# A change to a kernel

A Trainium2 kernel in raw Bass. Each change is traced through the code before it is run; then its result is given, and at the end why.

## The inputs

From the reference program:

~~~python
D_MODEL = 1024
BATCH = 1
SEQ = 1024
DEPTH = 1
D_MIX = D_MODEL
D_SGU = D_MIX // 2
SGU_GROUPS = 4
SGU_GROUP_DIM = D_SGU // SGU_GROUPS
CHUNK = 128
N_HEADS = 8
HEAD_DIM = (D_MIX - D_SGU) // N_HEADS
N_KV_HEADS = 2
GQA_GROUP = N_HEADS // N_KV_HEADS
ROT_DIM = HEAD_DIM // 4
ROPE_THETA = 500000.0
IDX_HEADS = 8
IDX_DIM = 64
TOPK_MAX = 256
Q_BLOCK = 128
D_FF = 4 * D_MODEL
EPS = 1e-6
COL_SIZES = (D_SGU, D_SGU,
             N_HEADS * HEAD_DIM,
             N_KV_HEADS * HEAD_DIM,
             N_KV_HEADS * HEAD_DIM,
             IDX_HEADS * IDX_DIM,
             IDX_DIM,
             IDX_HEADS)
D_IN = sum(COL_SIZES)
_first_inputs = first_inputs
_narrow_inputs = first_inputs
RWKV_WIDTH = D_MODEL // 2
RWKV_HEAD = 64
RWKV_HEADS = RWKV_WIDTH // RWKV_HEAD
DECAY_LORA = 64
AAA_LORA = 64
GATE_LORA = 128
LNX_EPS = 64e-5
DECAY_SCALE = math.exp(-0.5)
SSM_WIDTH = D_MODEL // 2
SSM_GROUP = 16
SSM_GROUPS = SSM_WIDTH // SSM_GROUP
SSM_STATE = 64
def setup_inputs(seed=0):
    out = dict(first_inputs(seed))
    for name, value in second_inputs(seed + 1).items():
        if name != "x":
            out[name + "_2"] = value
    return out
def setup_inputs(seed=0):
    import zlib
    import numpy as np
    out = dict(_drawn_inputs(seed))
    spreads = {}
    factors = {}
    for name, (base, spread) in spreads.items():
        noise = np.random.default_rng([zlib.crc32(name.encode()), seed]).standard_normal(out[name].shape)
        drawn = base * np.exp(spread * noise) if base else spread * noise
        out[name] = __import__('jax').numpy.asarray(drawn.astype(out[name].dtype))
    for name, factor in factors.items():
        out[name] = (out[name] * factor).astype(out[name].dtype)
    return out
~~~

## The kernel

This version passes the check below. Parts that the changes do not touch are left out, as marked.

~~~python
from contextlib import ExitStack, nullcontext
import numpy as np
import concourse.bass as bass
from concourse import mybir
P = 128
S = 1024
D = 1024
HALF = 512
KT = D // P
NT = S // P
D_SGU = 512
HEADS = 8
HD = 64
TOPK = 256
# ... lines 15 to 61 left out
        self.sem = nc.alloc_semaphore(name) if ctx is None else ctx.enter_context(nc.semaphore(name))
# ... lines 63 to 67 left out
        self.sem, self.of, self.base, self.every = of.sem, of, base, every
    def at(self, count):
        return self.of.n + self.base + self.every * count
class Core:
    def __init__(self, nc, ctx, dram):
        self.nc, self.ctx, self.dram = nc, ctx, dram
        self.names, self.shared, self.passing = {}, {}, None
        self.ring_order, self.ring_turn = [], 0
        self.psum = ctx.enter_context(nc.psum_tensor("psum", [P, 8, HALF], F32))
# ... lines 77 to 99 left out
        self.dve_done = self.flag("dve_done")
        self.pool_done = self.flag("pool_done")
# ... lines 102 to 104 left out
    def sbuf(self, ctx, name, shape, dt=F32):
        n = self.names[name] = self.names.get(name, 0) + 1
        return ctx.enter_context(self.nc.sbuf_tensor(name if n == 1 else f"{name}_{n}", shape, dt))
# ... lines 108 to 116 left out
    def shared_flag(self, name):
        if name not in self.shared:
            self.shared[name] = Signal(self.nc, self.ctx, name)
        return self.shared[name]
# ... lines 121 to 125 left out
    def stay_busy(self, pe, bank, times):
        for _ in range(times):
            pe.matmul(self.psum[:, bank, 0:P], self.const("ident"), self.const("ident"), start=True, stop=True)
# ... lines 129 to 135 left out
    def const(self, name):
        at, n = CONST_AT[name]
        return self.consts[:, at:at + n]
class Chain:
    def __init__(self, eng, of):
        self.eng, self.of, self.n = eng, of, of.n
    def step(self, ins):
        ins.then_inc(self.of.sem, 1)
        self.n += 1
        return self.n
    def wait(self, n=None):
# ... lines 147 to 151 left out
    sem, value = chain
# ... lines 153 to 169 left out
def rms_norm(nc, K, ctx, src, tiles, out, gain, bias=None, add=None, size=None, eps="eps",
             side=None, store=None):
# ... lines 172 to 277 left out
def opening(nc, K, x, of, cos, sin, room, w_val):
    LATER = 2 * KT
    FIRST_BY_PE, ALTERNATE = KT + 1, 3
    psum = K.psum
    with ExitStack() as ctx:
# ... lines 283 to 285 left out
        part, row, sq = room[:, 0, :], room[0:1, 1, :], room[:, 2:4, :]
# ... lines 287 to 297 left out
        _, after = K.turn_of_ring()
# ... lines 299 to 308 left out
        with nc.Block(no_gpsimd_drain=True) as block:
# ... lines 310 to 368 left out
            def _(dve):
                c = Chain(dve, K.dve_done)
                def add_slab(i):
# ... lines 372 to 377 left out
                    else:
                        dve.wait_ge(slab_added.sem, i)
                        ins = dve.scalar_tensor_tensor(out=to, in0=w, scalar=silu_c[:, k:k + 1], in1=to,
# ... lines 381 to 387 left out
                c(dve.tensor_scalar(turns[:, P:2 * P], K.const("rope_swap"), 1.0, None, op0=ALU.mult, op1=ALU.add,
                                    accum_out=other_sign[:]))
# ... lines 390 to 419 left out
            def _(act):
# ... lines 421 to 438 left out
                act.wait_ge(K.dve_done.sem, at["angle"])
                act.activation(cos[:], sin[:], ACT.Abs).then_inc(K.act_done.sem, 1)
                act.wait_ge(K.act_done.sem, act0 + 2)
                act.activation(cos[:], cos[:], ACT.Sin, scale=-1.0, bias=quarter[:]).then_inc(K.act_done.sem, 1)
                act.activation(sin[:], sin[:], ACT.Sin).then_inc(K.act_done.sem, 1)
# ... lines 444 to 455 left out
SCORED = [7, 6, 5, 4, 3, 2]
SIGNED = 2
HALF_ULP = 2.0 ** -24 * (1 + 2.0 ** -20)
def score_at(b):
    return P * (b * (b + 1) // 2)
# ... lines 461 to 473 left out
def rotate_and_score(nc, K, x, parts, rot, cos, sin, packed, partner, score, val, w_idx, w_val, bits):
# ... lines 475 to 477 left out
    psum = K.psum
    used0, loaded0 = K.slab_used.n + RING, [f.n for f in K.slab_loaded]
    ahead, after = K.turn_of_ring()
# ... lines 481 to 485 left out
    with ExitStack() as ctx:
# ... lines 487 to 514 left out
        with nc.Block(no_gpsimd_drain=True) as block:
# ... lines 516 to 547 left out
            def _(pe):
# ... lines 549 to 562 left out
                pe.wait_ge(K.shared_flag("w_val_landed").sem, K.shared_flag("w_val_landed").n)
# ... lines 564 to 591 left out
            def _(act):
# ... lines 593 to 609 left out
                for t in range(N):
# ... lines 611 to 616 left out
                    act.activation(rot[:, t, :], two(2 * (t % 2)), ACT.Copy).then_inc(K.acc_free.sem, 1)
# ... lines 618 to 620 left out
            def _(pool):
# ... lines 622 to 629 left out
                def unpack(g):
                    pool.wait_ge(rotated, g + 1)
                    for n, t in enumerate(GROUPS[g]):
                        for h in range(2):
                            at = 2 * TURN * n + h * TURN
                            pool.dma_start(rot[h * HD:h * HD + TURN, t, :], packed[at:at + TURN, :]).then_inc(unpacked.sem, 16)
# ... lines 636 to 648 left out
                pool.memset(score[:, 0:score_at(2)], 0.0).then_inc(causal_done, 1)
# ... lines 650 to 654 left out
                pool.wait_ge(causal_done, 3 + len(SCORED))
            @block.vector
            def _(dve):
# ... lines 658 to 661 left out
                def rotate(g):
# ... lines 663 to 665 left out
                    dve.stream_shuffle(other[rows], packed[rows, :], PARTNER).then_inc(swapped, 1)
                    dve.wait_ge(swapped, g + 1)
                    dve.tensor_tensor(out=packed[rows, :], in0=packed[rows, :], in1=cos[rows, :], op=ALU.mult).then_inc(times_cos, 1)
                    dve.tensor_tensor(out=other[rows], in0=other[rows], in1=sin[rows, :], op=ALU.mult).then_inc(times_sin, 1)
                    dve.wait_ge(times_cos, g + 1)
                    dve.wait_ge(times_sin, g + 1)
                    dve.tensor_tensor(out=packed[rows, :], in0=packed[rows, :], in1=other[rows], op=ALU.subtract).then_inc(rotated, 1)
# ... lines 673 to 677 left out
                def add_mod(q):
# ... lines 679 to 689 left out
                    else:
                        dve.wait_ge(mod_added.sem, mod_added.n + q)
                        ins = dve.scalar_tensor_tensor(out=to, in0=slab, scalar=weight, in1=to, op0=ALU.mult,
                                                       op1=ALU.add)
                    ins.then_inc(mod_added.sem, 1)
                def add_head(i):
# ... lines 696 to 703 left out
                    else:
                        dve.wait_ge(score_added, i)
                        ins = dve.scalar_tensor_tensor(out=to, in0=relu(i), scalar=w, in1=to, op0=ALU.mult, op1=ALU.add)
# ... lines 707 to 736 left out
    K.tile_split.n += KT
    for t in range(N):
# ... lines 739 to 746 stand in the diff
    NARROW, FOLDS = TILES - 1, 3
    UNFOLDED = (0, 10, 11, 12, 13, 14, 15, 20, 21, 22, 26, 29)
    folded = [i for i in range(31) if i not in UNFOLDED]
    LEFT = (SCORED[NARROW] + 1) * P >> (FOLDS - 1)
    ours, theirs = slice(SIGNED, TILES), slice(0, SIGNED)
    slabs = 2 * RING
    ahead, after = K.turn_of_ring()
    assert ahead
    with ExitStack() as ctx:
# ... lines 756 to 762 left out
        power = K.sbuf(ctx, "minus_half", [P, 1])
        above = K.sbuf(ctx, "above", [P, 2, S], mybir.dt.uint8)
# ... lines 765 to 771 stand in the diff
        bias = K.sbuf(ctx, "b_spatial", [P, 4, P])
        ms = K.sbuf(ctx, "mean_squares", [P, NT, 4])
        marks = K.sbuf(ctx, "marks", [P, (SCORED[NARROW] + 1) * P])[:]
        partner = K.sbuf(ctx, "rot_partners", [P, S])
        mixed = [rot[:, 2 + m // 2, m % 2 * HALF:(m % 2 + 1) * HALF] for m in range(4)] * 2
        mixed[6:8] = [merged[:, 4, m * HALF:(m + 1) * HALF] for m in range(2)]
        gated_squares = [rot[:, o, :] for o in GATED_SQUARES]
        gated_squared = K.sq_ready
        scrap = mixed[0]
        used0, loaded0, load0 = K.slab_used.n, [f.n for f in K.slab_loaded], K.load_done.n
        pool0, pe0 = K.pool_done.n, K.pe_done.n
        mod_made = K.shared_flag("mod_added")
        (slab_rounded, slab_split, token_ready, token_gelued, gate_gelued, squared, mean_made, power_set, inverted, normed, mask_made,
         mix_ready, mix_biased, test_made, signs_counted, narrow_folded, rows_packed, rotated) = (K.flag(n).sem for n in (
# ... lines 786 to 791 left out
        with nc.Block(no_gpsimd_drain=True) as block:
            @block.sync
            def _(sp):
                sp.dma_start(w[:], K.dram["w_spatial"]).then_inc(K.load_done.sem, 16)
                sp.dma_start(bias[:], K.dram["b_spatial"].broadcast_to([P, 4, P])).then_inc(K.load_done.sem, 16)
                sp.wait_ge(K.shared_flag("rot_unpacked").sem, K.shared_flag("rot_unpacked").n)
                for n, t in enumerate(LAST_ROTATED):
                    for h in range(2):
                        at, of = (2 * n + h) * TURN, h * HD
                        sp.dma_start(packed[at:at + TURN, :], rot[of:of + TURN, t, :]).then_inc(rows_packed, 16)
# ... lines 802 to 810 left out
                for n, t in enumerate(LAST_ROTATED):
                    for h in range(2):
                        at = (2 * n + h) * TURN
                        sp.dma_start(rot[h * HD:h * HD + TURN, t, :], packed[at:at + TURN, :]).then_inc(unpacked.sem, 16)
            @block.tensor
            def _(pe):
# ... lines 817 to 855 left out
                def mix(g):
# ... lines 857 to 860 left out
                    for h in range(2):
                        for q in range(4):
# ... lines 863 to 868 stand in the diff
                for n in range(4):
                    for k in range(4):
# ... lines 871 to 882 left out
                mix(0)
                gate(2)
# ... lines 885 to 899 stand in the diff
                    act.wait_ge(K.slab_used.sem, used0 + RING + RING + t + 1)
                    act.wait_ge(K.pe_done.sem, pe0 + 1)
                    act.activation(zu[:, t, :], K.psum[:, 2 * t:2 * t + 2, :].rearrange("p b f -> p (b f)"),
                                   ACT.Gelu_apprx_tanh).then_inc(gate_gelued, 1)
                def square(n):
# ... lines 905 to 907 left out
                    for g in range(4):
                        ins = act.activation(scrap[:, g * P:(g + 1) * P], zv[:, n, g * P:(g + 1) * P], ACT.Square,
                                             accum_out=ms[:, n, g:g + 1])
# ... lines 911 to 924 left out
                def count_signs(i):
                    act.wait_ge(test_made, i + 1)
                    for j in range(SIGNED):
                        b = SCORED[j]
                        if i:
                            act.wait_ge(signs_counted, SIGNED * (i - 1) + j + 1)
# ... lines 931 to 942 stand in the diff
                        gelu(n)
                    if i in SQUARES:
                        square(SQUARES[i])
                    if i in ROUNDED:
# ... lines 947 to 955 stand in the diff
                    b, before = SCORED[NARROW], FOLDS * folded.index(i)
                    pool.wait_ge(test_made, i + 1)
                    pool.tensor_scalar(marks, score[:, score_at(b):score_at(b + 1)], test[:, NARROW:NARROW + 1].bitcast(F32),
                                       None, op0=ALU.is_ge).then_inc(narrow_folded, 1)
# ... lines 960 to 988 left out
                def rotate_last(part):
                    rows, other = packed[turned_rows, :], partner[turned_rows, :]
                    if part == 0:
                        pool.wait_ge(rows_packed, 6 * 16 * len(LAST_ROTATED))
                        ins = pool.tensor_tensor(out=rows, in0=rows, in1=cos[turned_rows, :], op=ALU.mult)
                    elif part == 1:
                        ins = pool.tensor_tensor(out=other, in0=other, in1=sin[turned_rows, :], op=ALU.mult)
                    else:
                        pool.wait_ge(rotated, 2)
                        ins = pool.tensor_tensor(out=rows, in0=rows, in1=other, op=ALU.subtract)
                    ins.then_inc(rotated, 1)
                def gated(m):
                    g, h = m // 2, m % 2
                    pool.wait_ge(mix_biased, m + 1)
                    pool.tensor_tensor(out=zu[:, g, h * HALF:(h + 1) * HALF], in0=mixed[m],
                                       in1=zu[:, g, h * HALF:(h + 1) * HALF], op=ALU.mult).then_inc(K.pool_done.sem, 1)
# ... lines 1005 to 1009 left out
                for i in range(31):
                    if i in folded:
                        fold_narrow(i)
                    else:
                        pool.wait_ge(test_made, i + 1)
# ... lines 1015 to 1022 left out
                    for n in SCALED.get(i, ()):
                        scale(n)
                    for t in REST.get(i, ()):
# ... lines 1026 to 1032 stand in the diff
            def _(dve):
                c = Chain(dve, K.dve_done)
                def add_bias(m):
                    g = m // 2
                    dve.wait_ge(mix_ready, m + 1)
                    if m in (4, 5):
                        dve.wait_ge(K.pool_done.sem, pool0 + m - 3)
                    dve.scalar_tensor_tensor(
# ... lines 1041 to 1043 left out
                        .then_inc(mix_biased, 1)
# ... lines 1045 to 1048 left out
                def count_above(j, limit, op=ALU.is_ge):
                    if counted[j % 2]:
                        c.wait(counted[j % 2])
                    counted[j % 2] = c.step(dve.tensor_scalar(
                        above[:, j % 2, 0:(SCORED[j] + 1) * P], keys(j), limit, None, op0=op, op1=ALU.add,
                        accum_out=count[:, j:j + 1]))
                    return counted[j % 2]
# ... lines 1056 to 1059 left out
                def count_folded(i):
                    dve.wait_ge(narrow_folded, FOLDS * (folded.index(i) + 1))
                    c.wait(counted[NARROW % 2])
                    counted[NARROW % 2] = c.step(dve.tensor_scalar(
                        above[:, NARROW % 2, 0:LEFT], marks[:, 0:LEFT], 1.0, None, op0=ALU.mult, op1=ALU.add,
                        accum_out=count[:, NARROW:NARROW + 1]))
# ... lines 1066 to 1075 left out
                def add_mod_bias():
# ... lines 1077 to 1081 left out
                    for first, gain in ((16, "g_post_mix"), (40, "g_post_ffn")):
                        ins = dve.tensor_tensor(out=K.mod[:, first:first + 8], in0=K.mod[:, first:first + 8],
# ... lines 1084 to 1106 left out
                c.wait(next_test(theirs, 30, tested))
                dve.sem_inc(test_made, 1)
                for i in range(31):
# ... lines 1110 to 1116 left out
                    taken = c.step(dve.scalar_tensor_tensor(out=take[:, ours], in0=count[:, ours], scalar=TOPK - 0.5,
                                                            in1=below[:, ours], op0=ALU.is_ge, op1=ALU.not_equal))
                    dve.wait_ge(signs_counted, SIGNED * (i + 1))
                    theirs_taken = c.step(dve.tensor_tensor(out=take[:, theirs], in0=count[:, theirs], in1=most[:],
                                                            op=ALU.is_le))
                    added = add_bit(ours, bit, taken)
                    theirs_added = add_bit(theirs, bit, theirs_taken)
                    if bit:
                        tested = next_test(ours, bit - 1, added)
                        next_test(theirs, bit - 1, theirs_added)
# ... lines 1127 to 1142 stand in the diff
    K.load_done.n += 32
    unpacked.n += 32 * len(LAST_ROTATED)
    K.pool_done.n += 6
    K.pe_done.n += 1
    K.sq_ready.n += len(GATED_SQUARES)
    mod_made.n += 1
# ... lines 1149 to 1155 stand in the diff
    steps = [(b, u) for b in order for u in range(HEADS)]
    pairs = len(steps) // 2
    EVICT, DIVIDE, SQUARE, MEAN, SCALE, STORE = 18, 19, 19, 20, 21, 23
    BY_TOKEN, TURN_Y, VALUES_FROM = 9, 11, 5
    banks = [(i, half) for i, (b, _) in enumerate(steps) for half in range(1 if b < 4 else 2)]
    bank_of = {step: n for n, step in enumerate(banks)}
    last_bank = [max(n for n, (of, _) in enumerate(banks) if of == i) for i in range(len(steps))]
# ... lines 1163 to 1170 left out
    with ExitStack() as ctx:
        logit = rot[:, 0:COPIES, :]
        above = K.sbuf(ctx, "above", [P, S], mybir.dt.uint8)
        equal, rank = K.sbuf(ctx, "equal", [P, S]), K.sbuf(ctx, "rank", [P, S])
        count, need = K.sbuf(ctx, "count", [P, 1]), K.sbuf(ctx, "ties_needed", [P, 1])
# ... lines 1176 to 1179 left out
        y = K.sbuf(ctx, "y_by_token", [P, 2, HEADS, HD])
        scrap = K.sbuf(ctx, "square_out", [P, HEADS * HD])
# ... lines 1182 to 1188 left out
             "y_turned", "y_stored", "power_set", "gated_gain_taken"))
        psum = K.psum
# ... lines 1191 to 1196 stand in the diff
                return psum[:, bank, 0:n]
            return psum[:, bank:bank + 2, :].rearrange("p b f -> p (b f)")[:, 0:n]
        def wait_copied(eng, n):
            eng.wait_ge(p_copied[copier(n)], copied_by[n])
        def turned_bank(n):
# ... lines 1202 to 1204 left out
            return (turned[:, (i // HEADS) % 2, k:k + width, u % 2, u // 2, :],
                    psum[:, TURNED + n % 2, 0:width * P].rearrange("p (k t) -> p k t", t=P))
        def copies_of(i, who):
# ... lines 1208 to 1216 stand in the diff
            if steps[i][0] < 4:
                return [LOGITS + i % 4]
# ... lines 1219 to 1223 left out
        def wait_turned(eng, n):
            i = banks[n][0]
            eng.wait_ge(p_turned, n + 1)
            if i >= 2 * HEADS:
                eng.wait_ge(pv_ready, i // HEADS - 1)
        with nc.Block(no_gpsimd_drain=True) as block:
            @block.gpsimd
            def _(pool):
                for h in range(2):
                    half = gated[:, 3, h * HALF:(h + 1) * HALF]
                    pool.tensor_tensor(out=half, in0=out[:, 0, h * HALF:(h + 1) * HALF], in1=half, op=ALU.mult) \
                        .then_inc(K.pool_done.sem, 1)
# ... lines 1236 to 1243 stand in the diff
                wait_ties(pool, 1)
                for t in range(4):
                    pool.wait_ge(gain_taken, t + 1)
                    pool.tensor_tensor(out=gated[:, t, :], in0=gated[:, t, :], in1=gated_root, op=ALU.mult) \
                        .then_inc(gated_normed.sem, 1)
# ... lines 1249 to 1254 left out
            def _(pe):
# ... lines 1256 to 1297 left out
                def by_token(a):
                    pe.wait_ge(y_evicted, a + 1)
                    for j in range(4):
                        mm = pe.transpose(psum[:, VALUES + a % 2, j * P:(j + 1) * P], y_t[:, a % 2, j * P:(j + 1) * P],
                                          K.const("ident"))
                    mm.then_inc(y_by_token, 1)
                def turn_y(a):
                    pe.wait_ge(y_scaled, a + 1)
                    flat = y[:, a % 2].rearrange("p h d -> p (h d)")
                    for j in range(4):
# ... lines 1308 to 1319 stand in the diff
                    if p < pairs:
                        logits(p)
                    if p < 4:
                        K.stay_busy(pe, LOGITS + 1, 3)
                    if 1 <= p <= pairs:
                        turn(2 * p - 2)
                    if p == VALUES_FROM:
                        pe.wait_ge(gated_rooted.sem, gated_rooted.n + 1)
                    if VALUES_FROM <= p <= pairs:
                        values((p - VALUES_FROM) // 4, (p - VALUES_FROM) % 4)
                    if p == pairs + 1:
                        for part in range(4):
# ... lines 1332 to 1339 stand in the diff
                        turn_y(a)
            @block.scalar
            def _(act):
                def exponentials(i):
                    b, u = steps[i]
                    a, n = i // HEADS, (b + 1) * P
# ... lines 1346 to 1348 left out
                    act.activation(logit[:, i % COPIES, 0:n], logit[:, i % COPIES, 0:n], ACT.Exp, scale=-1.0,
                                   bias=low[:, a % 2, u:u + 1], accum_out=total[:, a % SUMS, u:u + 1]) \
# ... lines 1351 to 1354 left out
                def mean_square(a):
# ... lines 1356 to 1358 left out
                    act.activation(scrap[:], y[:, a % 2].rearrange("p h d -> p (h d)"), ACT.Square,
                                   accum_out=ms[:, a % 2:a % 2 + 1]).then_inc(y_squared, 1)
                def log_gated():
                    act.wait_ge(gated_summed.sem, gated_summed.n + 1)
                    act.activation(gated_root, psum[:, GATED_SUM:GATED_SUM + 2, :].rearrange("p b f -> p (b f)"), ACT.Ln,
                                   scale=1.0 / D_SGU, bias=K.col("eps")).then_inc(gated_rooted.sem, 1)
                def root_gated():
                    act.wait_ge(gated_rooted.sem, gated_rooted.n + 1)
                    act.activation(gated_root, gated_root, ACT.Exp, scale=-0.5).then_inc(gated_rooted.sem, 1)
# ... lines 1368 to 1376 stand in the diff
                        root_gated()
                    for n in copies_of(i - 1, 0):
# ... lines 1379 to 1381 left out
                    for a in due(i, EVICT, HEADS):
                        evict(a)
                    for a in due(i, SQUARE, HEADS):
                        mean_square(a)
            @block.vector
            def _(dve):
# ... lines 1388 to 1393 stand in the diff
                    if part == 0:
                        c(dve.tensor_scalar(above[:, 0:n], s, found_j, None, op0=ALU.is_gt, op1=ALU.add,
                                            accum_out=count[:]))
                    if part == 1:
                        c(dve.tensor_scalar(same, s, found_j, AWAY, op0=ALU.not_equal, op1=ALU.mult))
                    if part == 2:
                        c(dve.tensor_scalar(need[:], count[:], -AWAY, AWAY * TOPK, op0=ALU.mult, op1=ALU.add))
                        c(dve.tensor_tensor_scan(at, away[:].broadcast_to([P, n]), same, 0.0, ALU.add, ALU.subtract))
                    if part == 3:
                        c(dve.scalar_tensor_tensor(out=same, in0=at, scalar=need[:], in1=same, op0=ALU.subtract,
                                                   op1=ALU.min))
# ... lines 1405 to 1417 stand in the diff
                                             in1=never[:, score_at(b):score_at(b + 1)], scale=-HD ** -0.5,
                                             scalar=3.0e38, op0=ALU.add, op1=ALU.min,
                                             accum_out=low[:, a % 2, u:u + 1]).then_inc(logits_masked, 1)
                def divide(a):
                    dve.wait_ge(exp_done, HEADS * (a + 1))
# ... lines 1423 to 1430 left out
                def mean(a):
                    m = ms[:, a % 2:a % 2 + 1]
                    dve.wait_ge(y_squared, a + 1)
                    dve.tensor_scalar(m, m, 1.0 / (HEADS * HD), EPS, op0=ALU.mult, op1=ALU.add).then_inc(mean_made, 1)
# ... lines 1435 to 1439 left out
                def store(a):
                    b = order[a]
                    dve.wait_ge(y_turned, a + 1)
                    dve.tensor_tensor(out=out[:, :, b * P:(b + 1) * P],
# ... lines 1444 to 1450 stand in the diff
                    if i % 2:
                        for n in copies_of(i - 2, 1):
                            to, of = turned_bank(n)
                            wait_turned(dve, n)
                            dve.tensor_copy(to, of).then_inc(copied_by_dve, 1)
                    if i // HEADS < len(SCORED):
                        select(i // HEADS, i % HEADS)
                    for a in due(i, DIVIDE, HEADS):
                        divide(a)
                    for a in due(i, MEAN, HEADS):
                        mean(a)
                    for a in due(i, SCALE, HEADS):
                        scale(a)
# ... lines 1464 to 1470 stand in the diff
    SLOTS, REC = 6, 7 * HALF
    x_kept, p1_kept_dram, hid_dram, s2_dram = kept
    ahead, after = K.turn_of_ring()
    assert ahead
    halves = (slice(0, HALF), slice(HALF, S))
    (x, x_operand), (room, room_operand), (hid_b, hid_operand) = x_twin, room_twin, hid_twin
    psum = K.psum
    ones = K.const("ones")
# ... lines 1479 to 1518 left out
    with ExitStack() as ctx:
        pairs, pairs_operand = K.twin(ctx, "h_half", [P, 2 * KT * HALF])
        parts, parts_operand = K.twin(ctx, "weight_parts", [P, 4 * KT * P])
# ... lines 1522 to 1647 left out
        with nc.Block(no_gpsimd_drain=True) if shared_block is None else nullcontext(shared_block) as block:
# ... lines 1649 to 1810 left out
            def _(pe):
# ... lines 1812 to 1869 left out
                def sum_squares(bank, group, begins=True, idle=0):
                    many = SQUARES[group][1]
                    for i in range(many):
                        j = begin[group] + i
                        K.stay_busy(pe, 4, idle)
                        wait(pe, sq_made, j + 1)
                        sum_of(bank, sq_at(j), begins=begins and i == 0, ends=i == many - 1).then_inc(sq_summed.sem, 1)
# ... lines 1877 to 1893 left out
                def up(what, i):
                    side, slot, of, bank = {
# ... lines 1896 to 2334 left out
            def _(dve):
# ... lines 2336 to 2352 left out
                def step(ins):
                    made[0] += 1
                    ins.then_inc(tmp_made.sem, 1)
# ... lines 2356 to 2405 left out
                def rest_of_first_h(k):
# ... lines 2407 to 2409 left out
                    if bias is None:
                        ins = dve.tensor_tensor(out=low, in0=of, in1=high, op=ALU.subtract)
                    else:
                        ins = dve.scalar_tensor_tensor(out=low, in0=of, scalar=bias(k), in1=high, op0=ALU.add, op1=ALU.subtract)
# ... lines 2414 to 2418 left out
                def make_term(of, a, b, sign=None):
                    if sign is None:
                        ins = dve.tensor_tensor(out=wide(of[2]), in0=a, in1=b, op=ALU.subtract)
                    else:
                        ins = dve.scalar_tensor_tensor(out=wide(of[2]), in0=a, scalar=-1.0, in1=b, op0=ALU.mult, op1=ALU.subtract)
# ... lines 2424 to 2749 left out
ALPHA, RHO, BETA, KAPPA, BETA_END, KAPPA_END, V_PART, N_PARTS = 0, 1, 2, 3, 4, 5, 6, 7
SHIFT_ORDER = (13, 12) + tuple(first + j for j in range(WT) for first in (0, 4, 8))
def shift_and_features(nc, K, h, parts, parts_dram, decay_dram, gate_dram, mag, s5_dram, w_ahead, block):
# ... lines 2753 to 2756 left out
    psum = K.psum
# ... lines 2758 to 2762 left out
    ahead, after = K.turn_of_ring()
# ... lines 2764 to 2783 left out
    with ExitStack() as ctx:
# ... lines 2785 to 2796 left out
        dt, are, small, em, theta, turns, cos, sin, half, t0, t1, nr, ar, ai, rden, cr, ci = (
# ... lines 2798 to 2886 left out
                    done(("before", j, g), dve.tensor_tensor(out=tmp[:, g, :], in0=run[:, g, :], in1=rate[:, g, :],
                                                             op=ALU.subtract))
# ... lines 2889 to 3347 left out
                    act.wait_ge(dve_sem, dve_at["before", j, g])
# ... lines 3349 to 3426 left out
def rwkv_chunks(nc, K, parts_dram, con, decay, y, bonus, gate, room, more_room, u_tokens, u_dram, block, w_parts):
    H, LEVELS = HEADS, 4
    TURNS = 4
    with ExitStack() as ctx:
# ... lines 3431 to 3450 left out
        parts = room.rearrange("p a s -> p (a s)")[:, 0:2 * N_PARTS * W2] \
# ... lines 3452 to 3474 left out
        psum = K.psum
# ... lines 3476 to 3500 left out
        with nullcontext():
# ... lines 3502 to 3518 left out
            def _(pe):
# ... lines 3520 to 3616 left out
                def grow(n, lv):
# ... lines 3618 to 3875 left out
            def _(dve):
# ... lines 3877 to 3940 left out
                def make_rho(n):
                    dve.wait_ge(maps_ready, n + 1)
                    for c in range(2):
                        ins = dve.tensor_tensor(out=rho[:, c], in0=bank_heads(4 + c, P)[:, :, 0:CH],
                                                in1=parts[:, n % 2, RHO, :, chunk(c)], op=ALU.add)
                    ins.then_inc(rho_made, 1)
                def make_y(n):
                    dve.wait_ge(inside_copied, 2 * n + 2)
                    dve.wait_ge(y_ready, n + 1)
                    for c in range(2):
                        at = y[:, :, n * P + c * CH:n * P + (c + 1) * CH]
                        ins = dve.tensor_tensor(out=at, in0=bank_heads(5)[:, c * WT:(c + 1) * WT, :], in1=at, op=ALU.add)
                    ins.then_inc(y_made, 1)
                def scale_y(n):
                    dve.wait_ge(rooted, n + 1)
                    dve.wait_ge(squared, n + 1)
                    for j in range(WT):
                        at = y[:, j, tokens(n)]
                        ins = dve.scalar_tensor_tensor(out=at, in0=at, scalar=K.col("lnx_w", j),
# ... lines 3960 to 4024 left out
            def _(pool):
# ... lines 4026 to 4041 left out
                def decays(n):
                    if n:
                        pool.wait_ge(m_made, n)
                    for c in range(2):
                        ins = pool.tensor_tensor(
# ... lines 4047 to 4075 left out
    ahead, after = K.turn_of_ring()
# ... lines 4077 to 4153 left out
def rwkv_output(nc, K, out, y, parts, w_parts, g_a, gate_dram, s5, s5_dram, u_dram, last_tile, block):
# ... lines 4155 to 4158 left out
    psum = K.psum
    used0, loaded0 = K.slab_used.n + RING, [f.n for f in K.slab_loaded]
    high0, split0, tile0, xhigh0 = K.slab_high.n, K.slab_split.n, K.tile_split.n, K.tile_high.n
    free0, gated0, load0, pool0 = K.acc_free.n + 2, K.posted.n + 2, K.load_done.n, K.pool_done.n
    ahead, after = K.turn_of_ring()
# ... lines 4164 to 4299 left out
def ssm_blocks(nc, K, s5, u, y, block):
    mag, table, q, win_t, toeplitz = s5
    N, B, QUADS = SSM_TILES, BLOCK, SSM_TILES // 4
    psum = K.psum
    with ExitStack() as ctx:
# ... lines 4305 to 4317 left out
        with nullcontext():
# ... lines 4319 to 4359 left out
            def _(pe):
# ... lines 4361 to 4369 left out
                def state_inputs(four):
                    pe.wait_ge(u_copied, 2 * four + 2)
                    if four >= 2:
                        pe.wait_ge(K.dve_done.sem, at["turned", four - 2])
# ... lines 4374 to 4391 left out
                def add_states(four):
                    if four == 0:
                        pe.wait_ge(q_landed.sem, q_landed.n + 16)
                    for o in range(2):
                        pe.wait_ge(K.dve_done.sem, at["states", four, o])
# ... lines 4397 to 4462 left out
def combine(nc, K, ya, yb, ys, gate, gate_dram, last_four, block):
# ... lines 4464 to 4470 left out
    psum = K.psum
    weights = [K.dram["w_glu"][n // 2 + KT * (n % 2)] for n in range(N)]
    ahead, after = K.turn_of_ring()
# ... lines 4474 to 4478 left out
    with ExitStack() as ctx:
# ... lines 4480 to 4483 left out
        gated, mixed, half_ready, half_passed = (K.flag(n).sem for n in (
# ... lines 4485 to 4488 left out
        with nullcontext():
# ... lines 4490 to 4569 left out
            def _(dve):
# ... lines 4571 to 4576 left out
                def gate_value(t):
                    dve.wait_ge(landed[t // 2].sem, landed0[t // 2] + 16)
                    dve.wait_ge(K.acc_free.sem, accfree0 + 2 * t + 1)
                    dve.tensor_tensor(out=yb[:, t, :], in0=yb[:, t, :], in1=gate[:, t, :], op=ALU.mult).then_inc(gated, 1)
                def mix(t, cols, count):
                    dve.wait_ge(gated, t + 1)
# ... lines 4583 to 4609 left out
def build(nc, dram):
    with ExitStack() as ctx:
        K = Core(nc, ctx, dram)
        full, narrow = KT * P, WT * P
        K.ring_order = [
            (dram["w_ada"], full), ([dram["w_rot"][t] for t in ROT_ORDER], full), (dram["w_v"], full),
            (dram["w_out"], full), ([dram["w_shift"][t] for t in SHIFT_ORDER], full), (dram["w_u2"], full),
            (dram["w_rwkv_proj"], narrow), ([dram["w_glu"][n // 2 + KT * (n % 2)] for n in range(2 * KT)], narrow),
            (dram["w_out2"], full),
        ]
        K.passing = []
        x_t = dram["x"].rearrange("(t p) s -> p t s", p=P)
        merged, merged_operand = K.twin(ctx, "merged", [P, KT, S])
        with ExitStack() as proj:
            rot = K.sbuf(proj, "q_k_qi_ki", [P, 10, S])
            val = K.sbuf(proj, "values", [P, NT, P])
            w_idx = K.sbuf(proj, "w_idx", [P, NT, HEADS])
# ... lines 4627 to 4632 stand in the diff
                    parts = K.pair(inner, "h", [P, KT, S])
# ... lines 4634 to 4641 stand in the diff
            ("x_kept", (P, KT, S)), ("first_products", (FT // 2, P, HALF)), ("hidden_terms", (FT // 2, P, 7 * HALF)),
            ("weight_sums", (FT // 2, P, HALF)))] for n in range(2)]
        mag = K.sbuf(ctx, "magnitude", [P, SSM_TILES])
        shared = ExitStack()
        block = shared.enter_context(nc.Block(no_gpsimd_drain=True))
        with ExitStack() as mid:
            x2 = K.twin(mid, "x2", [P, KT, S])
            o, o_operand = K.twin(mid, "o", [P, FT // 2, HALF])
            w_ahead = mix_and_ffn(nc, K, x2, (merged, merged_operand), (o, o_operand), dram["w_out"], x_t, dram["w_ff1"], dram["w_ff2"], lambda t: K.mod[:, 32 + t:33 + t],
# ... lines 4651 to 4659 left out
            parts = x2[1][:], o_operand[:].rearrange("p (t a) f -> p t (a f)", a=2)
# ... lines 4661 to 4805 left out
    name, shape = _OUT
# ... lines 4807 to 4810 left out
~~~

## The check

Each version is built for the chip and then run in the instruction-level simulator with its race detector on. The run must end, and the outputs must be finite and agree with the reference within bounds. A version can fail by a data race, a semaphore race, a deadlock, NaN or inf, wrong values, a read of memory that it has not written, or a refusal by the build. The simulator fills memory that was never written with NaN and refuses most reads of bytes that still belong to an earlier tile. The race detector takes semaphore waits and drains, with what follows from them, as order. Queue order serves between TensorE's matmuls and transposes, except in the row-tile case below; on another engine it does not order a compute instruction's write after an earlier compute instruction's read, whatever the distance. It also counts as data races, when nothing orders them, two engines on one PSUM bank and 32-partition quadrant, reads included; two matmuls from different row tiles of one tiling mode into one bank and quadrant; and two Pool instructions in which different Q7 cores both read or both write the same 16 partitions, the cores being counted from each operand's start partition. A wait on an engine's compute instruction covers its earlier compute instructions. Most reads of SBUF or PSUM bytes last written under another tensor's name are refused, padding included.

## Change 1, to the kernel above

~~~diff
--- before.py
+++ after.py
@@ -739,8 +739,8 @@
         K.slab_loaded[t % RING].n += 16
     for q in range(FIRST_BY_RING, LATER):
         K.slab_loaded[2 + q % 2].n += 16
-GATED_SQUARES, GATED_SUM = (0, 1, 4), 0
-def select_and_gate(nc, K, parts, merged, score, bits, rot, found, cos, sin, packed):
+GATED_SQUARES, GATED_SUM = (0, 1), 0
+def select_and_gate(nc, K, parts, merged, score, bits, rot, found, side, cos, sin, packed):
     high, low = parts
     zu = merged[:, 0:4, :]
     TILES = len(SCORED)
@@ -765,7 +765,7 @@
         signs = K.sbuf(ctx, "signs", [P, SIGNED, S], mybir.dt.bfloat16)
         count = K.sbuf(ctx, "count", [P, TILES])
         below = K.sbuf(ctx, "below_zero", [P, TILES])
-        most, side, grow = (K.sbuf(ctx, n, [P, SIGNED]) for n in ("most_less", "side", "to_next"))
+        most = K.sbuf(ctx, "most_less", [P, SIGNED])
         take, sign, test, top = (ints(n, [P, TILES]) for n in ("bit_taken", "sign_bits", "test_bits", "top_bit"))
         step = ints("step_bits", [P, 31, TILES])
         w = K.sbuf(ctx, "w_spatial", [P, 4, P])
@@ -863,6 +863,13 @@
                             mm = pe.matmul(K.psum[:, 2 * g + h, q * P:(q + 1) * P], zv[:, h * 4 + q, g * P:(g + 1) * P],
                                            w[:, g, :], start=True, stop=True)
                         mm.then_inc(mix_ready, 1)
+                def sum_squares(t):
+                    if t == 0:
+                        pe.wait_ge(mix_biased, 2)
+                    pe.wait_ge(gated_squared.sem, gated_squared.n + t + 1)
+                    for h in range(2):
+                        pe.matmul(K.psum[:, GATED_SUM + h, :], K.const("ones"), gated_squares[t][:, h * HALF:(h + 1) * HALF],
+                                  start=(t == 0), stop=False)
                 for n in range(4):
                     for k in range(4, KT):
                         tokens(n, k, 4, 3)
@@ -885,15 +892,11 @@
                 mix(1)
                 gate(3)
                 mix(2)
-                pe.wait_ge(mix_biased, 1)
-                K.stay_busy(pe, 0, 20)
+                sum_squares(0)
+                pe.wait_ge(mix_biased, 3)
+                K.stay_busy(pe, 2, 6)
                 mix(3)
-                pe.wait_ge(mix_biased, 4)
-                for t, squares in enumerate(gated_squares):
-                    pe.wait_ge(gated_squared.sem, gated_squared.n + t + 1)
-                    for h in range(2):
-                        pe.matmul(K.psum[:, GATED_SUM + h, :], K.const("ones"), squares[:, h * HALF:(h + 1) * HALF],
-                                  start=(t == 0), stop=False)
+                sum_squares(1)
             @block.scalar
             def _(act):
                 def gelu_gate(t):
@@ -931,12 +934,16 @@
                         act.activation(signs[:, j, 0:(b + 1) * P], score[:, score_at(b):score_at(b + 1)], ACT.Sign,
                                        scale=side[:, j:j + 1], bias=test[:, j:j + 1].bitcast(F32),
                                        accum_out=count[:, j:j + 1]).then_inc(signs_counted, 1)
+                def square_gated(t):
+                    act.wait_ge(K.pool_done.sem, pool0 + 2 * t + 2)
+                    act.activation(gated_squares[t], zu[:, t, :], ACT.Square).then_inc(gated_squared.sem, 1)
                 round_slab(0)
                 round_slab(1)
                 act.activation(scrap[:, 0:1], K.col("eps"), ACT.Gelu_apprx_tanh)
                 GELUS = {2: (0,), 3: (1,), 5: (2, 3), 10: (4,), 11: (5,), 15: (6, 7)}
                 SQUARES = {4: 0, 6: 1, 7: 2, 8: 3, 12: 4, 16: 5, 17: 6, 18: 7}
                 ROUNDED, GATES = {13: 0, 14: 1, 20: 2, 21: 3}, {19: 0, 22: 1, 25: 2, 29: 3}
+                GATED_SQUARED = {28: 0, 30: 1}
                 for i in range(31):
                     count_signs(i)
                     for n in GELUS.get(i, ()):
@@ -947,9 +954,8 @@
                         round_half(ROUNDED[i])
                     if i in GATES:
                         gelu_gate(GATES[i])
-                for t, squares in enumerate(gated_squares):
-                    act.wait_ge(K.pool_done.sem, pool0 + 2 * t + 2)
-                    act.activation(squares, zu[:, t, :], ACT.Square).then_inc(gated_squared.sem, 1)
+                    if i in GATED_SQUARED:
+                        square_gated(GATED_SQUARED[i])
             @block.gpsimd
             def _(pool):
                 def fold_narrow(i):
@@ -1026,7 +1032,6 @@
                         rest_of_half(t)
                     for m in GATED.get(i, ()):
                         gated(m)
-                pool.wait_ge(test_made, 32)
                 gated(4)
                 gated(5)
             @block.vector
@@ -1127,16 +1132,7 @@
                         c.wait()
                         dve.sem_inc(test_made, 1)
                 c.wait()
-                c(dve.tensor_tensor(out=found[:, theirs], in0=found[:, theirs], in1=top[:, theirs], op=ALU.bitwise_or))
-                dve.sem_inc(test_made, 1)
-                for j in range(SIGNED):
-                    count_above(j, found[:, j:j + 1].bitcast(F32), ALU.is_gt)
-                c(dve.scalar_tensor_tensor(out=grow[:], in0=found[:, theirs].bitcast(F32), scalar=-HALF_ULP, in1=side[:],
-                                           op0=ALU.mult, op1=ALU.mult))
-                c(dve.scalar_tensor_tensor(out=grow[:], in0=count[:, theirs], scalar=TOPK - 0.5, in1=grow[:],
-                                           op0=ALU.is_ge, op1=ALU.mult))
-                c(dve.tensor_tensor(out=found[:, theirs].bitcast(F32), in0=found[:, theirs].bitcast(F32), in1=grow[:],
-                                    op=ALU.add))
+                c.step(dve.tensor_tensor(out=found[:, theirs], in0=found[:, theirs], in1=top[:, theirs], op=ALU.bitwise_or))
                 K.dve_done.n = c.n
                 add_bias(6)
                 add_bias(7)
@@ -1149,7 +1145,7 @@
     K.slab_used.n += slabs
     for f in K.slab_loaded:
         f.n += 32
-def attend(nc, K, rot, val, never, found, out, gated):
+def attend(nc, K, rot, val, never, found, side, out, gated):
     LOGITS, TURNED, VALUES = 4, 2, 0
     COPIES, SUMS = 4, 4
     order = [1] + SCORED + [0]
@@ -1191,6 +1187,7 @@
         p_copied = (copied_by_act, copied_by_dve)
         gated_squares = turned[:, 1].rearrange("p k g j t -> p (k g j t)")[:, 0:S]
         gated_root = rot[:, COPIES, :]
+        squares_of = {2: gated_root, 3: gated_squares}
         gated_squared, gated_summed, gated_rooted, gated_normed = K.sq_ready, K.sq_used, K.root_ready, K.scaled
         def keys(bank, n):
             if n <= HALF:
@@ -1208,9 +1205,11 @@
             if not 0 <= i < len(steps):
                 return []
             return [n for n in range(bank_of[(i, 0)], last_bank[i] + 1) if copier(n) == who]
-        tie_steps, before_ties = 6, K.dve_done.n + 1
-        def wait_ties(eng, a):
-            eng.wait_ge(K.dve_done.sem, before_ties + tie_steps * (a + 1))
+        tie_steps, settle_steps, before_ties = 6, 4, K.dve_done.n + 1
+        def ties_of(j):
+            return before_ties + tie_steps * (j + 1) + settle_steps * min(j + 1, SIGNED)
+        def wait_ties(eng, j):
+            eng.wait_ge(K.dve_done.sem, ties_of(j))
         def logit_banks(i):
             if i < HEADS:
                 return [LOGITS + 2 * (i % 2)]
@@ -1236,8 +1235,8 @@
                 pool.memset(power[:], -0.5).then_inc(power_set, 1)
                 wait_ties(pool, 0)
                 for t in range(4):
-                    if t == 3:
-                        pool.wait_ge(gated_squared.sem, gated_squared.n + 1)
+                    if t in squares_of:
+                        pool.wait_ge(gated_squared.sem, gated_squared.n + t - 1)
                     pool.tensor_scalar(gated[:, t, :], gated[:, t, :], K.col("g_out_sgu", t), None, op0=ALU.mult) \
                         .then_inc(gain_taken, 1)
                 pool.wait_ge(gated_rooted.sem, gated_rooted.n + 2)
@@ -1308,12 +1307,13 @@
                         mm = pe.transpose(psum[:, VALUES + a % 2, j * P:(j + 1) * P], flat[:, j * P:(j + 1) * P],
                                           K.const("ident"))
                     mm.then_inc(y_turned, 1)
-                def sum_gated():
-                    pe.wait_ge(gated_squared.sem, gated_squared.n + 1)
+                def sum_gated(t):
+                    pe.wait_ge(gated_squared.sem, gated_squared.n + t - 1)
                     for h in range(2):
-                        mm = pe.matmul(psum[:, GATED_SUM + h, :], K.const("ones"), gated_squares[:, h * HALF:(h + 1) * HALF],
-                                       start=False, stop=True)
-                    mm.then_inc(gated_summed.sem, 1)
+                        mm = pe.matmul(psum[:, GATED_SUM + h, :], K.const("ones"),
+                                       squares_of[t][:, h * HALF:(h + 1) * HALF], start=False, stop=(t == 3))
+                    if t == 3:
+                        mm.then_inc(gated_summed.sem, 1)
                 for name in ("rot_unpacked", "rot_last_unpacked"):
                     pe.wait_ge(K.shared_flag(name).sem, K.shared_flag(name).n)
                 for p in range(pairs + 5):
@@ -1332,8 +1332,8 @@
                             values(NT - 1, part)
                     if 1 <= p <= pairs:
                         turn(2 * p - 1)
-                    if p == 2:
-                        sum_gated()
+                    if p in (1, 2):
+                        sum_gated(p + 1)
                     for a in due(p, BY_TOKEN, 4):
                         by_token(a)
                     for a in due(p, TURN_Y, 4):
@@ -1368,9 +1368,10 @@
                 for i in range(len(steps) + 8):
                     if i < len(steps):
                         exponentials(i)
-                    if i == 3:
-                        act.wait_ge(K.pool_done.sem, K.pool_done.n + 2)
-                        act.activation(gated_squares, gated[:, 3, :], ACT.Square).then_inc(gated_squared.sem, 1)
+                    if i in (1, 3):
+                        act.wait_ge(K.pool_done.sem, K.pool_done.n + i - 1)
+                        act.activation(squares_of[2 + i // 2], gated[:, 2 + i // 2, :], ACT.Square) \
+                            .then_inc(gated_squared.sem, 1)
                     if i == 5:
                         log_gated()
                     if i == 9:
@@ -1388,6 +1389,15 @@
                 c = Chain(dve, K.dve_done)
                 selected = []
                 c(dve.memset(away[:], AWAY))
+                def settle(j):
+                    n, found_j = (SCORED[j] + 1) * P, found[:, j:j + 1].bitcast(F32)
+                    c(dve.tensor_scalar(above[:, 0:n], never[:, score_at(SCORED[j]):score_at(SCORED[j] + 1)], found_j, None,
+                                        op0=ALU.is_gt, op1=ALU.add, accum_out=count[:]))
+                    c(dve.scalar_tensor_tensor(out=need[:], in0=found_j, scalar=-HALF_ULP, in1=side[:, j:j + 1],
+                                               op0=ALU.mult, op1=ALU.mult))
+                    c(dve.scalar_tensor_tensor(out=need[:], in0=count[:], scalar=TOPK - 0.5, in1=need[:],
+                                               op0=ALU.is_ge, op1=ALU.mult))
+                    c(dve.tensor_tensor(out=found_j, in0=found_j, in1=need[:], op=ALU.add))
                 def select(j, part):
                     s, n = never[:, score_at(SCORED[j]):score_at(SCORED[j] + 1)], (SCORED[j] + 1) * P
                     found_j, same, at = found[:, j:j + 1].bitcast(F32), equal[:, 0:n], rank[:, 0:n]
@@ -1405,13 +1415,15 @@
                     if part == 4:
                         c(dve.scalar_tensor_tensor(out=s, in0=s, scalar=found_j, in1=same, op0=ALU.is_le, op1=ALU.mult))
                         selected.append(c.n)
-                        assert c.n == before_ties + tie_steps * (j + 1)
+                        assert c.n == ties_of(j)
                 def mask(i):
                     b, u = steps[i]
                     a, n = i // HEADS, (b + 1) * P
                     if u == 0 and b in SCORED:
                         c.wait(selected[a - 1])
                     dve.wait_ge(logits_ready, i + 1)
+                    if i == 2:
+                        dve.wait_ge(K.pool_done.sem, K.pool_done.n)
                     if i >= COPIES:
                         dve.wait_ge(p_turned, last_bank[i - COPIES] + 1)
                     dve.tensor_tensor_reduce(out=logit[:, i % COPIES, 0:n], in0=keys(logit_banks(i)[0], n),
@@ -1444,7 +1456,12 @@
                                       in0=psum[:, VALUES + a % 2, :].rearrange("p (j t) -> p j t", t=P),
                                       in1=K.col("g_out_attn", 0, 4).unsqueeze(2).broadcast_to([P, 4, P]),
                                       op=ALU.mult).then_inc(y_stored, 1)
+                last_rows_back = K.shared_flag("rot_last_unpacked")
+                dve.wait_ge(last_rows_back.sem, last_rows_back.n)
+                settle(0)
                 for i in range(len(steps) + 10):
+                    if i == HEADS - 3:
+                        settle(1)
                     if i < len(steps) and i % 2 == 0:
                         mask(i)
                         mask(i + 1)
@@ -1464,7 +1481,7 @@
                     for a in due(i, STORE, HEADS):
                         store(a)
                 K.dve_done.n = c.n
-        for f, n in ((gated_squared, 1), (gated_summed, 1), (gated_rooted, 2), (gated_normed, 4), (K.pool_done, 2)):
+        for f, n in ((gated_squared, 2), (gated_summed, 1), (gated_rooted, 2), (gated_normed, 4), (K.pool_done, 2)):
             f.n += n
 def mix_and_ffn(nc, K, x_twin, room_twin, hid_twin, weights, x_from, w_up, w_down, gain, bias, first, x_dram, kept, out=None, shared_block=None):
     OUTS, MIX, PAIRS, STEPS = 4, 2 * KT, FT // 2, 56
@@ -4627,6 +4644,7 @@
             score = K.sbuf(proj, "score", [P, score_at(NT)])
             bits = K.sbuf(proj, "bit_table", [P, 2, 31], I32)
             found = K.sbuf(proj, "found_bits", [P, len(SCORED)], I32)
+            side = K.sbuf(proj, "side", [P, SIGNED])
             with ExitStack() as angles:
                 cos, sin, packed = (K.sbuf(angles, name, [P, S]) for name in ("cos", "sin", "rot_rows"))
                 with ExitStack() as inner:
@@ -4634,8 +4652,8 @@
                     w_val = score[:, 0:KT * 136].rearrange("p (k f) -> p k f", k=KT)
                     opening(nc, K, merged, x_t, cos, sin, rot, w_val)
                     rotate_and_score(nc, K, merged, parts, rot, cos, sin, packed, score[:, 0:S], score, val, w_idx, w_val, bits)
-                select_and_gate(nc, K, parts, merged, score, bits, rot, found, cos, sin, packed)
-            attend(nc, K, rot, val, score, found, merged[:, 4:8, :], merged[:, 0:4, :])
+                select_and_gate(nc, K, parts, merged, score, bits, rot, found, side, cos, sin, packed)
+            attend(nc, K, rot, val, score, found, side, merged[:, 4:8, :], merged[:, 0:4, :])
         K.clear_passing()
         x3 = nc.dram_tensor("x3", (P, KT, S), F32).ap()
         kept = [[nc.dram_tensor(f"{name}_{n}", shape, F32).ap() for name, shape in (
~~~

### Trace

**Step 1. Hunks in order.**
- Globals: `GATED_SQUARES` loses tile 4, and `select_and_gate` takes `side`.
- Scratch: `side` and `grow` leave the inner stack; `most` stays.
- Tensor: new `sum_squares(t)` on PSUM banks 0 and 1. The PE tail becomes sum 0, wait `mix_biased` 3, `stay_busy` on bank 2, `mix(3)`, sum 1.
- Scalar: squares move into the loop at i = 28 and 30, into `rot` tiles 0 and 1.
- Pool: the wait for `test_made` 32 goes.
- Vector: the final `sem_inc` and the tie correction leave; a single `c.step` remains.
- `attend`: gains `side`, `squares_of`, `settle`, new `ties_of`, `sum_gated(t)`, squares at i = 1 and 3, waits in `mask` and before `settle(0)`; `gated_squared` counts 2.
- `build`: `side` is allocated in `proj` and passed on.

**Step 2. Do banks 0 and 1 keep a correct sum?** `mix(0)` writes `2 * g + h`, banks 0 and 1, which `add_bias(0)` and `add_bias(1)` read. `sum_squares(0)` has `pe.wait_ge(mix_biased, 2)`, so those reads are over before it writes. It starts with `start=(t == 0)` on each bank: each matmul covers a full bank of 512 columns, so the has_written bits are cleared and set for all of it. `sum_squares(1)` uses `start=False`. Between them come `stay_busy` on bank 2 and `mix(3)` on banks 6 and 7. The Trainium skill's PSUM page says a `first_mm` clears only its own 2 KiB bank, so the partial sum survives.

**Step 3. Is bank 2 free for `stay_busy`?** `mix(1)` fills banks 2 and 3, and m = 2 is bank 2. `pe.wait_ge(mix_biased, 3)` follows `add_bias(2)`, its reader. Bank 3, perhaps still being read for m = 3, is not touched. `mix(3)` on banks 6 and 7 must follow `gelu_gate(3)`; that wait would stand in the unprinted head of `mix`, which the change leaves alone.

**Step 4. Can the squares inside the scalar loop deadlock?** At i = 28 the scalar engine runs `count_signs(28)`, giving `signs_counted` 58, then waits for `pool0 + 2`, which is gated(0) and gated(1). They need `mix_biased` 2, hence `mix(0)`, queued on PE ahead of `sum_squares(0)`. DVE needs `signs_counted` 60 only at its own i = 29. So a cycle would close with gated(1) at Pool trip 30 or later, or with its bias on DVE anywhere after that wait. `GATED` and the bias schedule are left out. Gate 0 is gelued at i = 19 and gate 1 at 22, which leaves room, but no printed line closes it.

At i = 30, `count_signs(30)` comes first, giving 62, so DVE can finish all of its trips. The wait for `pool0 + 4` then needs gated(2) and gated(3), from `mix(1)`. PE issued that before `sum_squares(0)`. `add_bias(6)` and `add_bias(7)` need `mix(3)`, which needs square 0 and gate 3 (i = 29), both earlier in the scalar queue than square 1. No cycle in these edges.

**Step 5. What did the removed `test_made` 32 protect?** It has one printed waiter, the deleted Pool line. Increments are now 1 + 30 = 31, and the largest remaining printed wait is i + 1 = 31. gated(4) and gated(5) still wait `mix_biased` 5 and 6. They read `rot` tile 2 and write `zu[:, 2]`. ACT squares only tiles 0 and 1 in this function, so nothing else loses its order.

**Step 6. Can `attend` overwrite `rot` tile 2 under the Pool tail?** The block has `no_gpsimd_drain=True`, so gated(5) may still run. `mask(2)` writes `logit[:, 2]`, which is that tile. The new `if i == 2: dve.wait_ge(K.pool_done.sem, K.pool_done.n)` holds it until `pool0 + 6`, both reads included. `mask(0)` and `mask(1)` write tiles 0 and 1, last read by PE; both wait `logits_ready`, raised by later PE work, and that covers the earlier matmuls.

**Step 7. Squares 2 and 3.** At i = 1 ACT waits `K.pool_done.n + 0`, so `gated[:, 2]` is complete, and writes `rot` tile 4 (`gated_root`). At i = 3 it waits `+ 2` for `gated[:, 3]`. PE at p = 1 waits `gated_squared.n + 1` and at p = 2 waits `+ 2`; the base already includes the 2 of `K.sq_ready.n += len(GATED_SQUARES)`. The first needs only `exponentials(1)`, hence `logits(0)`, and the second `exponentials(3)`, hence `logits(1)`. PE issues both earlier.

Does `log_gated` overwrite tile 4 too soon? It waits `gated_summed`, raised at t = 3 after both sums. Pool scales `gated[:, t]` in place at t = 2 and 3 only after `gated_squared.n + t - 1`, the reading square. The final sum has four tiles, as before (three plus one).

**Step 8. The counting of `dve_done`.** `before_ties` is the base plus one `memset`. `settle(0)` adds 4 and `select(0)` adds 1 + 1 + 2 + 1 + 1 = 6 by i = 4: `before_ties + 10`, and `ties_of(0)` is 6 + 4. `settle(1)` runs at i = 5; `select(1)` ends at i = 12 with 20 = 12 + 8. For j = 2 the sum is 26 = 18 + 8. The assertion holds for each. Pool's `wait_ties` values correspond to `select` ends, not to a `settle`.

**Step 9. Does `settle` compute the same correction?** It counts scores above `found_j`, forms `found * -HALF_ULP * side`, keeps it where the count reaches `TOPK - 0.5`, and adds it. That is the deleted arithmetic, one column at a time. `select(0)` rewrites only its own `score` slice, so the slice of j = 1 is intact at i = 5. Operands are SBUF tensors and [P, 1] columns from partition 0, legal for VectorE. The `c(...)` calls wait between steps in the way the existing `select` chain does.

`found` was last changed by `c.step` without a wait. The following `c(dve.memset(away[:], AWAY))` raises a later count on the same semaphore and orders that write.

**Step 10. Memory under `above`, `count` and `need`.** These reuse space of `cos`, `sin` and `packed`, which the last unpacking DMAs read. Earlier, `select` came after `mask(0)` and so after PE's wait for those DMAs; `settle(0)` comes before it. `dve.wait_ge(last_rows_back.sem, last_rows_back.n)` stands in front, and its count includes `unpacked.n += 32 * len(LAST_ROTATED)`. Pool's `rotate_last` precedes those DMAs, so it is covered as well.

`side` keeps one name and one address across both functions. Its writer lies in unprinted lines, but ACT already reads `side[:, j:j + 1]` as the scale in `count_signs`, so it is written before. The space moved is 8 bytes of data per partition.

**Step 11. Weighing.** No printed edge fails. The riskiest new access is DVE's early write of `above` and `need` over the space of `cos` and `packed`, closed by the `last_rows_back` wait; next is `mask(2)` over tile 2, closed by the `pool_done` wait. The remaining doubt is the unprinted `GATED` schedule against the wait at i = 28, which would hang. Another is a leftover unprinted use of `grow`, which the build would refuse. The forecast is that the version passes.

Verdict before the run: it passes the check (chance of passing: 79 in 100).

### Result

The version passed the check. It also gave the right result on a Trainium2 chip.

## Why change 1 passed

A near version failed with a data race:

~~~text
RaceCondition: Single-core race (core 0)
WRITE(q_k_qi_ki) without proper synchronization with prior op READ(q_k_qi_ki) which is Pool instruction #209, but this WRITE is only synchronized with Pool instructions through #208.
Prior Instruction I-2651 :  PL TensorTensor wait:S[mix_biased]>=5 out=[dt.float32@merged_set+2048:[[8192, 128], [1, 512]]] in=[dt.float32@q_k_qi_ki_set+2048:[[10240, 128], [1, 512]], dt.float32@merged_set+2048:[[8192, 128], [1, 512]]] op=AluOpType.mult  update:S[pool_done]++1
[cut]
~~~

From that version to this one:

~~~diff
--- before.py
+++ after.py
@@ -1423,4 +1423,6 @@
                         c.wait(selected[a - 1])
                     dve.wait_ge(logits_ready, i + 1)
+                    if i == 2:
+                        dve.wait_ge(K.pool_done.sem, K.pool_done.n)
                     if i >= COPIES:
                         dve.wait_ge(p_turned, last_bank[i - COPIES] + 1)
~~~

The easiest place to break is `rot` tile 2. gated(4) and gated(5) read its halves as `mixed[4]` and `mixed[5]`, and in `attend` mask(2) writes `logit[:, 2, 0:256]` there, on DVE.

In the kernel before the change, ACT's third square waited `pool0 + 2 * t + 2` = `pool0 + 6` and PE then read that square, so PE's later `logits_ready` carried both reads to DVE. The change keeps two squares in `select_and_gate`; the last waits `pool0 + 4`, which covers only gated(0) to gated(3). The third moves to ACT's i = 1 and gives mask(2) no order.

The new `if i == 2: dve.wait_ge(K.pool_done.sem, K.pool_done.n)` closes this: the base has grown by `K.pool_done.n += 6`, so gated(5) is done.

The near version lacks just that wait. Its message names a Pool read at `q_k_qi_ki_set+2048`, the first half of tile 2, after `S[mix_biased]>=5`: gated(4), Pool #209. The write was ordered only through #208, the Pool instruction just before it. The cut message does not print the writer; mask(2) is likely, since the added line stands only there. The rule, a write needs order after an earlier read on another engine, comes from the check and the message.

The trace in hindsight. The forecast was right, and step 6 decided it by the real guard, though without saying that the lost `pool0 + 6` square had ordered tile 2 before.

Step 5: "ACT squares only tiles 0 and 1" is false; `square(n)` also writes `scrap = mixed[0]`, in tile 2, last at i = 18. Step 7: "needs only `exponentials(1)`" is false; that square also waits `K.pool_done.n`, gated(5), and the second also waits `K.pool_done.n + 2`. Step 10: "cos, sin and packed, which the last unpacking DMAs read" is false; they read `packed` alone.

Steps 3, 4, 9 and 10 leaned on left-out lines: the head of `mix`, `GATED`, the body of `c`, the writer of `side`. The run settles the feared hang at i = 28 and the leftover `grow`.

To carry over. When a late consumer moves into the next function, list what its old semaphore wait ordered indirectly through other engines, and check that the first write over the reused buffer there is still ordered after the old readers, by its own wait or indirectly through other engines.
